# A change to a kernel

A Trainium2 kernel in raw Bass. Each change is traced through the code before it is run; then its result is given, and at the end why.

## The inputs

From the reference program:

~~~python
D_MODEL = 1024
BATCH = 1
SEQ = 1024
DEPTH = 2
N_ATTN_HEADS = 4
QK_NOPE_DIM = 128
QK_ROPE_DIM = 64
QK_HEAD_DIM = QK_NOPE_DIM + QK_ROPE_DIM
V_HEAD_DIM = 128
Q_RANK = 256
KV_RANK = 128
ATTN_WIDTH = N_ATTN_HEADS * V_HEAD_DIM
ROPE_THETA = 10000.0
Q_BLOCK = 128
CONV_CH = 512
CONV_WIDTH = 31
CONV_PAD = CONV_WIDTH // 2
D_MIX = ATTN_WIDTH + CONV_CH
IN_WIDTH = Q_RANK + KV_RANK + QK_ROPE_DIM + 2 * CONV_CH
N_EXPERTS = 16
CAPACITY_FACTOR = 2
EXPERT_FF = 1024
N_MOD = 6
EPS = 1e-6
DEPTH_2 = 1
HG_HEADS = 4
HG_KDIM = 128
HG_VDIM = 128
HG_WIDTH = HG_HEADS * HG_KDIM
CHUNK = 32
LRU_WIDTH = 512
LRU_BLOCKS = 8
LRU_BLOCK_DIM = LRU_WIDTH // LRU_BLOCKS
CONV_WIDTH_2 = 4
LRU_C = 8.0
D_MIX_2 = HG_WIDTH + LRU_WIDTH
D_IN = 4 * HG_WIDTH + 2 * LRU_WIDTH
D_FF = -(-8 * D_MODEL // (3 * 256)) * 256
_drawn_inputs = setup_inputs
def setup_inputs(seed=0):
    out = dict(first_inputs(seed))
    for name, value in second_inputs(seed + 1).items():
        if name != "x":
            out[name + "_2"] = value
    return out
def setup_inputs(seed=0):
    import zlib
    import numpy as np
    out = dict(_drawn_inputs(seed))
    spreads = {}
    factors = {'norm1_g': 4.03,
     'b_ada': 3.274,
     'q_latent_g': 8.0,
     'kv_latent_g': 4.405,
     'q_head_g': 8.0,
     'k_head_g': 8.0,
     'conv_b': 6.992,
     'conv_norm_g': 3.014,
     'conv_norm_b': 8.0,
     'norm2_g': 2.926,
     'mix_norm_w_2': 3.621,
     'hg_norm_w_2': 24.519,
     'lru_ba_2': 47.559,
     'lru_bx_2': 29.464,
     'ffn_norm_w_2': 13.245,
     'final_norm_w_2': 7.475,
     'conv_b_2': 4.688}
    for name, (base, spread) in spreads.items():
        noise = np.random.default_rng([zlib.crc32(name.encode()), seed]).standard_normal(out[name].shape)
        drawn = base * np.exp(spread * noise) if base else spread * noise
        out[name] = __import__('jax').numpy.asarray(drawn.astype(out[name].dtype))
    for name, factor in factors.items():
        out[name] = (out[name] * factor).astype(out[name].dtype)
    return out
~~~

## The kernel

This version passes the check below. Parts that the changes do not touch are left out, as marked.

~~~python
from contextlib import ExitStack, contextmanager
import numpy as np
import concourse.bass as bass
from concourse import mybir
F32 = mybir.dt.float32
F32R = mybir.dt.float32r
I32 = mybir.dt.int32
U32 = mybir.dt.uint32
ALU = mybir.AluOpType
ACT = mybir.ActivationFunctionType
AX = mybir.AxisListType
P = 128
S = 1024
D = 1024
DT = D // P
TB = S // P
HALF = 512
EPS = 1e-6
DEPTH = 2
HEADS = 4
NOPE = 128
ROPE = 64
QK = NOPE + ROPE
VD = 128
Q_RANK = 256
KV_RANK = 128
CONV_CH = 512
CT = CONV_CH // P
TAPS = 31
TAPS_PAD = 32
# ... lines 31 to 37 left out
YW = S + TAPS_PAD
IN_TILES = 12
SCALE = 1.0 / float(np.sqrt(QK))
EXPERTS = 16
# ... lines 42 to 45 left out
RAW = 6
# ... lines 47 to 49 left out
N_MOD = 6
ADA_RING = 8
LATE_RING = 4
LATE_CHUNKS = 4
LO_BUFS = 3
NEXT_RING = 4
CHUNK = 32
# ... lines 57 to 63 left out
FFT = DFF // P
# ... lines 65 to 80 left out
N_LC = _at
# ... lines 82 to 96 left out
    def __init__(self, eng, sem, base=0):
        self.eng, self.sem, self.base, self.n = eng, sem, base, 0
# ... lines 99 to 102 left out
    def wait(self, n=None):
# ... lines 104 to 107 left out
def build(nc, A):
    sem_names = {}
    with ExitStack() as top:
# ... lines 111 to 114 left out
        def sb(name, shape, dt=F32, ctx=top):
            return ctx.enter_context(nc.sbuf_tensor(new_name(name), shape, dt))
        sem_home = [top]
        def sem(name):
            assert name not in sem_names
            sem_names[name] = sem_home[0].enter_context(nc.semaphore(new_name("s_" + name)))
            return sem_names[name]
        @contextmanager
        def own_semaphores():
            before, home = set(sem_names), sem_home[0]
            with ExitStack() as mine:
                sem_home[0] = mine
                yield
                with nc.Block() as block:
                    @block.gpsimd
                    def _(pool):
                        own = sorted(sem_names[name].num for name in sem_names if name not in before)
                        for name in ("ex_gathered", "ex_scattered"):
                            if name in sem_names and name not in before:
                                pool.dma_reset(range(sem_names[name].num, sem_names[name].num + 1))
                        first = 0
                        for at in range(1, len(own) + 1):
                            if at == len(own) or own[at] != own[at - 1] + 1:
                                pool.sem_clear(range(own[first], own[at - 1] + 1))
                                first = at
                for name in set(sem_names) - before:
                    del sem_names[name]
            sem_home[0] = home
        psum = top.enter_context(nc.psum_tensor("psum", [P, 8, HALF], F32))
        def bank(i):
            return psum[:, i, :]
        def banks(i):
            return psum[:, i:i + 2, :].rearrange("p a b -> p (a b)")
# ... lines 148 to 155 left out
        sq_sum = sb("sq_sum", [P, S])
        first_w = sb("first_w", [P, 2, DT, P])
# ... lines 158 to 163 left out
        b_ada = sb("b_ada", [P, DEPTH, N_MOD, DT], F32, first_only)
        c_act = sb("c_act", [P, DT], F32, first_only)
        lcols = sb("lcols", [P, N_LC], F32, first_only)
        def cc(name):
            return const[:, CC[name][0]:CC[name][1]]
        ident, ones = cc("ident"), cc("ones")
# ... lines 170 to 305 left out
        def half_of(n):
            return slice(n * HALF, (n + 1) * HALF)
# ... lines 308 to 333 left out
        def inverse_norms(act, r, out, row, count=D):
# ... lines 335 to 340 left out
        def split_tensors(tag, K, ctx, parts=None):
# ... lines 342 to 347 left out
        def stream_tiles(sp, tiles, w, pairs, between=None):
            for b in range(2):
                sp.wait_ge(w["split"][b], 3)
                sp.dma_start(w["raw"][b][:], tiles(2 + b)).then_inc(w["loaded"][b], 16)
# ... lines 352 to 356 left out
                    sp.dma_start(w["raw"][b][:], tiles(2 * i + b)).then_inc(w["loaded"][b], 16)
# ... lines 358 to 435 left out
        def layer(l):
            with ExitStack() as ctx:
                modl = sb("modl", [P, N_MOD, DT], F32, ctx)
                gain = sb("gain", [P, 2, DT], F32, ctx)
                q_cols = {n: sb(n, [P, HEADS, TB], F32, ctx) for n in ("q_scale", "q_neg")}
                def lc(name):
                    return lcols[:, LC[name][0]:LC[name][1]]
                shift = (modl[:, 0, :], modl[:, 3, :])
                gate = (modl[:, 2, :], modl[:, 5, :])
# ... lines 445 to 475 stand in the diff
                for _ in range(n):
# ... lines 477 to 479 left out
                    acc = mix[:, HEADS + j, :]
                    dve.scalar_tensor_tensor(out=acc, in0=y[:, j, t:t + S], scalar=lc("conv_w")[:, j * TAPS_PAD + t:j * TAPS_PAD + t + 1], in1=acc,
# ... lines 482 to 484 left out
        def project(l, lcols, modl, gain, lc, shift, lat, y, mix, q):
            with ExitStack() as ctx:
# ... lines 487 to 491 left out
                gains, scaled, hi_done, full_done, h_ready, padded = [sem("pr_" + n) for n in (
# ... lines 493 to 500 left out
                with nc.Block() as block:
                    @block.sync
                    def _(sp):
                        tiles = tile_of(A["w_in"])
# ... lines 505 to 516 left out
                    def _(act):
# ... lines 518 to 522 left out
                        for k in range(DT):
# ... lines 524 to 526 left out
                            act.activation(h_hi[:, k, :], h[:, k % 2, :], ACT.Identity, scale=gain[:, 0, k:k + 1],
                                           bias=shift[0][:, k:k + 1]).then_inc(hi_done, 1)
                            act.wait_ge(hi_done, k + 1)
                            act.activation(h[:, k % 2, :], h[:, k % 2, :], ACT.Identity, scale=gain[:, 0, k:k + 1],
                                           bias=shift[0][:, k:k + 1]).then_inc(full_done, 1)
                        for j in range(CT):
                            act.activation(mix[:, HEADS + j, :], zero_row[:], ACT.Identity, scale=1.0,
                                           bias=lc("conv_b")[:, j:j + 1]).then_inc(padded, 1)
# ... lines 535 to 544 left out
                        def root(i, rank):
                            act.wait_ge(lat_summed, i + 1)
                            act.activation(lat_root[:, i, :], lat_sums[:, i * TB:(i + 1) * TB], ACT.Sqrt, bias=EPS,
                                           scale=1.0 / rank).then_inc(lat_rooted, 1)
# ... lines 549 to 719 left out
                            pool.tensor_copy(q["qs_hi"][:, two, :], q_nope[:, two, 0:P]).then_inc(staged[pair], 1)
                            pool.wait_ge(rope_loaded[pair], 64)
                            pool.tensor_copy(q["qs_rope_hi"][:, two, :], q["qs_rope"][:, two, :]).then_inc(staged[pair], 1)
                            pool.wait_ge(staged[pair], 2)
                            pool.tensor_tensor(q["qs_lo"][:, two, :], q_nope[:, two, 0:P], q["qs_hi"][:, two, :].bitcast(F32),
                                               ALU.subtract).then_inc(staged[pair], 1)
                            pool.tensor_tensor(q["qs_rope_lo"][:, two, :], q["qs_rope"][:, two, :], q["qs_rope_hi"][:, two, :].bitcast(F32),
                                               ALU.subtract).then_inc(staged[pair], 1)
# ... lines 728 to 921 left out
        def attend(l, lc, y, mix, q):
            q_nope, q_rope, v = q["q_nope"], q["q_rope"], q["v"]
            k_hi, k_lo, k_parts = q["k_hi"], q["k_lo"], q["k_parts"]
            with ExitStack() as ctx:
# ... lines 926 to 951 left out
                with nc.Block() as block:
# ... lines 953 to 1077 left out
                    def _(dve):
# ... lines 1079 to 1138 left out
                        add_row(CT - 1)
                        normalise(1, g + 3)
                        dve.wait_ge(means, 1)
# ... lines 1142 to 1148 stand in the diff
                mod_acc = [sb(f"lo_mod_acc{i}", [P, D], F32, ctx)[:] for i in range(2)]
                raw = [first_w[:, b, :, :] for b in range(2)] + [sb("lo_raw2", [P, DT, P], F32, ctx)[:]]
# ... lines 1151 to 1153 left out
                names = ("sq", "added", "scaled", "silu", "hi", "lo", "sq_done",
# ... lines 1155 to 1157 left out
                w_in = [sem(f"lo_w_in{b}") for b in range(LO_BUFS)]
# ... lines 1159 to 1162 left out
                def raw_of(n):
                    return raw[n % LO_BUFS] if n else first_out_tile()
                conv_r, r = norm_sems("cn"), norm_sems("lo")
                rows = [mix[:, HEADS + j, :] for j in range(CT)]
                var_bank, sum_bank = 6, 2
                tile_banks = (0, 4, 2)
                tiles = tile_of(A["w_out"])
                assert LATE_RING == HEADS
# ... lines 1171 to 1176 stand in the diff
                assert before_add + sum(tile_steps) == n_steps
                ends = [before_add + sum(tile_steps[:n + 1]) for n in range(DT - 1)]
                with nc.Block() as block:
                    @block.sync
                    def _(sp):
                        def load_tile(n):
                            if n > LO_BUFS:
                                sp.wait_ge(lo_split, n - LO_BUFS + 1)
                            sp.dma_start(raw_of(n), tiles(n + l * DT)).then_inc(w_in[n % LO_BUFS], 16)
                        def load_ada(first, end):
                            for q in range(first, end):
# ... lines 1188 to 1192 left out
                                row = (l * N_MOD + 2 + chunk) * DT + k
                                sp.dma_start(mix[:, q % LATE_RING, :], A["w_ada"][bass.ds(row, 1)].rearrange("a p m -> p (a m)")).then_inc(
# ... lines 1195 to 1200 stand in the diff
                        load_ada(LATE_RING, LATE_RING + before_add)
                        load_tile(2 * LO_BUFS)
# ... lines 1203 to 1211 left out
                    def _(pe):
                        def reduce_mod(c):
                            pe.wait_ge(ada_used, (c + 1) * DT)
                            mod_columns(pe, mod_psum[:, c * DT:(c + 1) * DT], mod_acc[c % 2]).then_inc(reduced, 1)
# ... lines 1216 to 1219 left out
                        for n in range(LO_BUFS):
                            pe.wait_ge(lo_split, n + 1)
                            for k in range(HEADS):
                                pe.wait_ge(lo_done, k + 1)
                                take(n, k)
                                if n == 1 and k == HEADS - 2:
                                    pe.wait_ge(added, CT - 1)
# ... lines 1227 to 1236 left out
                        for n in range(LO_BUFS, DT):
# ... lines 1238 to 1244 left out
                            for c in [c for c in range(1, LATE_CHUNKS) if ends[n - 2] < (c + 1) * DT <= ends[n - 1]]:
                                reduce_mod(c)
                        b = (DT - 1) % LO_BUFS
                        for half in range(2):
                            half_products(pe, tile_banks[b] + half, half, [(w_hi[b][:, k, :], w_lo[b][:, k, :], mix_hi[:, k, :], mix_lo[:, k, :])
                                                                            for k in range(DT)]).then_inc(w_used, 1)
                        last_row_sums(pe, r, sum_bank, sq[:, (DT - 1) % 2, :], x_sq_done, x_sq_added)
                        reduce_mod(LATE_CHUNKS - 1)
                    @block.vector
                    def _(dve):
                        def low_part(k):
                            dve.wait_ge(hi_done, k + 1)
                            dve.tensor_tensor(mix_lo[:, k, :], mix[:, k, :], mix_hi[:, k, :].bitcast(F32),
# ... lines 1258 to 1267 left out
                        def mod_steps(first, end):
                            for q in range(first, end):
# ... lines 1270 to 1273 left out
                                elif chunk >= 2:
                                    dve.wait_ge(reduced, chunk - 1)
                                mod_product(dve, mod_acc[chunk % 2], mix[:, q % LATE_RING, :], k).then_inc(ada_used, 1)
                        def add_square(n):
# ... lines 1278 to 1280 left out
                            dve.tensor_tensor(sq_sum[:], sq[:, 0, :] if n == 1 else sq_sum[:], sq[:, n % 2, :], ALU.add).then_inc(x_sq_added, 1)
# ... lines 1282 to 1292 left out
                        for j in range(CT):
                            dve.tensor_tensor(rows[j], rows[j], acc[:], ALU.mult).then_inc(scaled, 1)
# ... lines 1295 to 1301 left out
                        dve.wait_ge(reduced, 1)
                        dve.tensor_tensor(gate, mod_psum[:, 0:DT], b_ada[:, bass.ds(l, 1), 2, :].rearrange("p l j -> p (l j)"),
                                          ALU.add).then_inc(mods_done, 1)
                        dve.wait_ge(mods_done, 1)
                        for n in range(DT - 1):
# ... lines 1307 to 1309 left out
                            first = ends[n - 1] if n else before_add
# ... lines 1311 to 1318 left out
                            mod_steps(first + 1, ends[n])
                        n, last_banks = DT - 1, tile_banks[(DT - 1) % LO_BUFS]
                        for half in range(2):
                            at = half_of(half)
# ... lines 1323 to 1331 stand in the diff
                            b = n % LO_BUFS
                            if n:
                                act.wait_ge(w_in[b], 16 * (n // LO_BUFS + min(b, 1)))
                            if n >= LO_BUFS:
                                act.wait_ge(w_used, n - LO_BUFS + 1)
                            act.copy(w_hi[b][:], raw_of(n)).then_inc(hi_split, 1)
                        def square(j):
                            if j >= 2:
                                act.wait_ge(added, max(1, j - 2))
                            act.activation(sq[:, j % 2, :], rows[j], ACT.Square).then_inc(sq_done, 1)
                        act.copy(mix_hi[:, 0, :], mix[:, 0, :]).then_inc(hi_done, 1)
                        split_high(0)
                        square(0)
                        for k in range(1, HEADS):
                            act.copy(mix_hi[:, k, :], mix[:, k, :]).then_inc(hi_done, 1)
# ... lines 1347 to 1353 left out
                        for j in range(CT):
                            act.wait_ge(scaled, j + 1)
                            act.activation(rows[j], rows[j], ACT.Silu, scale=lc("conv_g")[:, j:j + 1],
                                           bias=lc("conv_nb")[:, j:j + 1]).then_inc(silu, 1)
                            act.wait_ge(silu, j + 1)
                            act.copy(mix_hi[:, HEADS + j, :], rows[j]).then_inc(hi_done, 1)
# ... lines 1360 to 1368 left out
                        for half in range(2):
# ... lines 1370 to 1376 stand in the diff
                token = sb("slot_token", [P, EXPERTS], F32, ctx)
                with ExitStack() as running:
                    raw = raw + [sb(f"ex_raw{i}", [P, 4, HALF], F32, running)[:] for i in range(len(raw), RAW - 1)]
                    raw.append(first_w[:].rearrange("p b k m -> p (b k m)").rearrange("p (a n) -> p a n", n=HALF))
                    hi, lo = ([sb(f"ex_{n}{i}", [P, 4, HALF], F32R, running) for i in range(SPLIT_EARLY)] for n in ("hi", "lo"))
# ... lines 1382 to 1389 stand in the diff
            sp.wait_ge(w_lo, 1)
# ... lines 1391 to 1408 stand in the diff
                assert CAP == P and S // 2 == HALF
                halves = sb("rt_halves", [P, TB // 2, 2, EXPERTS], F32, ctx)
                def quadrant(q):
                    return slice(q * 2 * EXPERTS, (q + 1) * 2 * EXPERTS)
                assert 4 * 2 * EXPERTS == P
                states = sq_sum[:, 0:HALF]
                per_quadrant = CAP // 4
                best, place = (sq_sum[:, HALF + n * per_quadrant:HALF + (n + 1) * per_quadrant] for n in range(2))
                place = place.bitcast(U32)
                best_row, place_row = (sq_sum[quadrant(0), HALF + n * CAP:HALF + (n + 1) * CAP] for n in range(1, 3))
# ... lines 1419 to 1421 left out
                def best_steps(r):
# ... lines 1423 to 1444 stand in the diff
                    return slice(row, row + 1)
# ... lines 1446 to 1452 stand in the diff
                                    sp.wait_ge(ada_used, q - NEXT_RING + 1)
                                row = nxt * N_MOD * DT + q
                                sp.dma_start(ada[q % NEXT_RING][:], A["w_ada"][bass.ds(row, 1)].rearrange("a p m -> p (a m)")).then_inc(
# ... lines 1456 to 1459 left out
                        for j in range(RAW):
                            if j not in WITH_MIX:
                                load_piece(sp, raw[j], 0, j).then_inc(loaded[j], 16)
                        load_ada(NEXT_RING, NEXT_RING + 2)
                        for t in range(TB):
                            sp.wait_ge(row_copied[t % 2], t // 2 + 1)
                            sp.dma_start(h2_rows[t * P:(t + 1) * P, :], rows[:, t % 2, :]).then_inc(rows_out[t % 2], 16)
                            load_ada(NEXT_RING + 2 + 2 * t, NEXT_RING + 4 + 2 * t)
                        for b in range(2):
# ... lines 1469 to 1485 stand in the diff
                        for blk in range(TB):
                            b = blk % 2
# ... lines 1488 to 1494 stand in the diff
                                for half in range(2):
# ... lines 1496 to 1518 stand in the diff
                                [P, TB // 2, EXPERTS]), ALU.mult).then_inc(aff_done, 1)
                        dve.wait_ge(aff_copied, 1)
# ... lines 1521 to 1533 left out
                        first, take = (pick[:, i, :] for i in range(2))
                        dve.tensor_tensor(slot_gate[:], chosen[:, 1, 0, :], flip_psum[:, 1, 1, :], ALU.max).then_inc(slots_done, 1)
# ... lines 1536 to 1540 left out
                        dve.tensor_copy(slots[:], token[:]).then_inc(slots_done, 1)
# ... lines 1542 to 1552 left out
                    def _(pe):
                        def mod_row_step(q):
                            c, k = divmod(q, DT)
                            pe.wait_ge(ada_in[q % NEXT_RING], 16 * (q // NEXT_RING + 1))
                            for half in range(2):
# ... lines 1558 to 1573 stand in the diff
                        pe.wait_ge(aff_done, 2)
                        for b in range(TB // 2):
# ... lines 1576 to 1581 stand in the diff
                                pe.wait_ge(row_copied[b], blk // 2)
                            for k in range(DT):
                                mm = pe.transpose(banks(2 + 4 * b)[:, k * P:(k + 1) * P], h[:, k, blk * P:(blk + 1) * P], ident)
# ... lines 1585 to 1591 left out
                        pe.transpose(back_psum[:, 2 * EXPERTS:4 * EXPERTS], best_row, both).then_inc(back, 1)
# ... lines 1593 to 1595 left out
                        if n_rows:
                            pe.wait_ge(row_taken, 4)
                            for j in range(DT // 2):
                                mm = pe.transpose(psum[:, cols_bank, j * P:(j + 1) * P], mod_rows[:, j * P:(j + 1) * P], ident)
                            mm.then_inc(mod_turned, 1)
        def expert_pieces(l):
            def load(sp, buf, e, j):
# ... lines 1603 to 1609 stand in the diff
                          for n, early in (("hi", hi), ("lo", lo)))
                xe = sb("xe", [P, D], F32, ctx)
                xe_hi, xe_lo = (sb("xe_" + n, [P, DT, P], F32R, ctx) for n in ("hi", "lo"))
# ... lines 1613 to 1635 left out
                turn_bank = (0, 1)
                hid_bank = (4, 5)
                silu_table = sb("silu_table", [P, 1], F32, ctx)
                def in_bank(i):
                    return bank(i).rearrange("p (k m) -> p k m", m=P)
                def four(b):
                    return slice(4 * b, 4 * b + 4)
                with nc.Block() as block:
# ... lines 1644 to 1775 left out
                    def _(act):
                        def split_hi(e, j):
# ... lines 1778 to 1780 left out
                                act.wait_ge(w_used, n - PARTS + 1)
                            act.copy(hi[j % PARTS][:], raw[j % RAW][:]).then_inc(w_hi, 1)
# ... lines 1783 to 1789 stand in the diff
                        def silu(e, f):
                            act.wait_ge(w_used, PIECES * e + 4 * f + 2)
                            act.activation(act_g[:, f, :], bank(2 * f), ACT.Silu).then_inc(silu_done, 1)
                        def output(e):
                            act.wait_ge(w_used, PIECES * e + PIECES)
                            act.wait_ge(ye_free, e + 1)
                            for o in range(2):
                                act.activation(ye[:, o * HALF:(o + 1) * HALF], bank(6 + o), ACT.Copy,
                                               scale=slot_gate[:, bass.ds(e, 1)]).then_inc(ye_done, 1)
                        def expert(e, more):
                            act.activation(silu_table[:], slot_gate[:, 0:1], ACT.Silu).then_inc(table_set, 1)
# ... lines 1801 to 1821 left out
                        act.wait_ge(w_used, PIECES * EXPERTS)
                        for o in range(2):
                            act.activation(last_hi[:, o * HALF:(o + 1) * HALF], bank(6 + o), ACT.Copy,
                                           scale=slot_gate[:, last:last + 1]).then_inc(last_hi_done, 1)
# ... lines 1826 to 1832 left out
                        for half in range(2):
                            act.wait_ge(x_added, DT + half)
                            act.activation(sq[:, (DT - 1) % 2, half_of(half)], x[:, DT - 1, half_of(half)], ACT.Square).then_inc(sq_done, 1)
                        inverse_norms(act, r, norm_bank, sq_sum)
                    @block.vector
                    def _(dve):
                        def split_lo(e, j):
                            dve.wait_ge(w_hi, PIECES * e + j + 1)
                            dve.tensor_tensor(lo[j % PARTS][:], raw[j % RAW][:], hi[j % PARTS][:].bitcast(F32), ALU.subtract).then_inc(w_lo, 1)
# ... lines 1842 to 1849 stand in the diff
                            dve.tensor_tensor(hid[:, f, :], act_g[:, f, :], bank(2 * f + 1), ALU.mult).then_inc(hid_done, 1)
                        def hidden_lo(e, f):
                            dve.wait_ge(hid_hi_done, 2 * e + f + 1)
                            dve.tensor_tensor(hid_lo[:, four(f), :], in_bank(hid_bank[f]), hid_hi[:, four(f), :].bitcast(F32),
# ... lines 1854 to 1876 left out
                        dve.tensor_scalar(onehot[:], token_row[:], token[:, last:last + 1], None, ALU.is_equal).then_inc(hot, 1)
# ... lines 1878 to 1901 left out
        def second(out):
            def s2(name):
                return scols[:, SC[name][0]:SC[name][1]]
            with ExitStack() as outer:
                parts = {n: [sb(f"w2_{n}{b}", [P, DT, P], F32R, outer) for b in range(2)] for n in ("hi", "lo")}
                with ExitStack() as ctx:
                    mix = sb("mix2", [P, DT, S], F32, ctx)
# ... lines 1909 to 1958 left out
                        tiles = tile_of(A["w_in"])
# ... lines 1960 to 2584 left out
                            sp.dma_start(so["raw"][b][:], tile_of(A["w_gate_up"])(b)).then_inc(next_in[b], 16)
# ... lines 2586 to 3188 left out
    def cols(v, rows=P):
# ... lines 3190 to 3209 left out
    w_in, layer_cols, w_uq, w_uk, w_uv = [], [], [], [], []
# ... lines 3211 to 3215 left out
        latents = [w[:, Q_RANK:o2], rope, rope, w[:, :Q_RANK]]
# ... lines 3217 to 3263 left out
        "w_in": np.concatenate(w_in + [tiles(w2_tiled)]), "w_uq": np.ascontiguousarray(np.stack(w_uq)), "w_uk": np.ascontiguousarray(np.stack(w_uk)),
# ... lines 3265 to 3282 left out
~~~

## The check

Each version is built for the chip and then run in the instruction-level simulator with its race detector on. The run must end, and the outputs must be finite and agree with the reference within bounds. A version can fail by a data race, a semaphore race, a deadlock, NaN or inf, wrong values, a read of memory that it has not written, or a refusal by the build. The simulator fills memory that was never written with NaN and refuses most reads of bytes that still belong to an earlier tile. The race detector takes semaphore waits and drains, with what follows from them, as order. Queue order serves between TensorE's matmuls and transposes, except in the row-tile case below; on another engine it does not order a compute instruction's write after an earlier compute instruction's read, whatever the distance. It also counts as data races, when nothing orders them, two engines on one PSUM bank and 32-partition quadrant, reads included; two matmuls from different row tiles of one tiling mode into one bank and quadrant; and two Pool instructions in which different Q7 cores both read or both write the same 16 partitions, the cores being counted from each operand's start partition. A wait on an engine's compute instruction covers its earlier compute instructions. Most reads of SBUF or PSUM bytes last written under another tensor's name are refused, padding included.

## Change 1, to the kernel above

~~~diff
--- before.py
+++ after.py
@@ -445,31 +445,33 @@
                 mix = sb("mix", [P, DT, S], F32, ctx)
                 assert CT == HEADS == 4
                 raw = [mix[:, row:row + 2, :].rearrange("p a (b n) -> p (a b) n", n=HALF) for row in (HEADS, HEADS + 2, 0, 2)]
-                with ExitStack() as mixing:
-                    mixing.enter_context(own_semaphores())
-                    with ExitStack() as before:
-                        y = sb("y", [P, CT, YW], F32, before)
-                        latents = before.enter_context(ExitStack())
-                        lat = sb("lat", [P, 4, S], F32, latents)
-                        first_flat = first_w[:].rearrange("p b k m -> p (b k m)")
-                        q_weights = {"w_uq": first_flat[:, 0:12 * P], "w_k": first_flat[:, 12 * P:16 * P]}
-                        project(l, lcols, modl, gain, lc, shift, lat, y, mix, q_weights)
-                        latents.close()
-                        q = {"k_hi": sb("k_hi", [P, HEADS, S], F32R, before)}
-                        q.update({n: sb(n, s, F32, before) for n, s in (
-                            ("q_nope", [P, HEADS, S]), ("q_rope", [P, HEADS // 2, S]), ("v", [P, TB, HEADS * VD]))})
-                        q.update(q_cols)
-                        q.update(q_weights)
-                        with ExitStack() as whole:
-                            q.update({n: sb(n, [P, HEADS, S], F32, whole) for n in ("k_nope", "k_rope")})
-                        q.update({n: sb(n, [P, HEADS, S], F32R, before) for n in ("k_lo", "k_parts")})
-                        q.update({n: sb(n, [P, HEADS, P], F32R, before) for n in ("qs_hi", "qs_lo", "qs_rope_hi", "qs_rope_lo")})
-                        q["qs_rope"] = sb("qs_rope", [P, HEADS, P], F32, before)
-                        heads(l, lc, lat, q, y, mix)
-                        attend(l, lc, y, mix, q)
-                    conv_norm_and_mix(l, lc, mix, gate[0], modl, raw)
-                with own_semaphores():
-                    experts_part(l, lc, modl, gain, shift[1], gate[1], raw)
+                with ExitStack() as routing:
+                    with ExitStack() as mixing:
+                        mixing.enter_context(own_semaphores())
+                        with ExitStack() as before:
+                            y = sb("y", [P, CT, YW], F32, before)
+                            latents = before.enter_context(ExitStack())
+                            lat = sb("lat", [P, 4, S], F32, latents)
+                            first_flat = first_w[:].rearrange("p b k m -> p (b k m)")
+                            q_weights = {"w_uq": first_flat[:, 0:12 * P], "w_k": first_flat[:, 12 * P:16 * P]}
+                            project(l, lcols, modl, gain, lc, shift, lat, y, mix, q_weights)
+                            latents.close()
+                            q = {"k_hi": sb("k_hi", [P, HEADS, S], F32R, before)}
+                            q.update({n: sb(n, s, F32, before) for n, s in (
+                                ("q_nope", [P, HEADS, S]), ("q_rope", [P, HEADS // 2, S]), ("v", [P, TB, HEADS * VD]))})
+                            q.update(q_cols)
+                            q.update(q_weights)
+                            with ExitStack() as whole:
+                                q.update({n: sb(n, [P, HEADS, S], F32, whole) for n in ("k_nope", "k_rope")})
+                            q.update({n: sb(n, [P, HEADS, S], F32R, before) for n in ("k_lo", "k_parts")})
+                            q.update({n: sb(n, [P, HEADS, P], F32R, before) for n in ("qs_hi", "qs_lo", "qs_rope_hi", "qs_rope_lo")})
+                            q["qs_rope"] = sb("qs_rope", [P, HEADS, P], F32, before)
+                            heads(l, lc, lat, q, y, mix)
+                            attend(l, lc, y, mix, q)
+                        router = {n: sb("rt_" + n, [P, DT, EXPERTS], F32, routing) for n in ("w_r", "w_gained")}
+                        conv_norm_and_mix(l, lc, mix, gate[0], modl, raw, gain, router)
+                    with own_semaphores():
+                        experts_part(l, lc, modl, gain, shift[1], gate[1], raw, router)
         def conv_taps(dve, lc, y, mix, step, done):
             at = [done]
             def more(n):
@@ -1142,7 +1144,7 @@
                         for j in range(CT):
                             dve.scalar_tensor_tensor(out=rows[j], in0=banks(2 * mean_slot), scalar=-1.0 / CONV_CH, in1=rows[j],
                                                      op0=ALU.mult, op1=ALU.add).then_inc(centred, 1)
-        def conv_norm_and_mix(l, lc, mix, gate, modl, pieces_raw):
+        def conv_norm_and_mix(l, lc, mix, gate, modl, pieces_raw, gain, router):
             with ExitStack() as ctx:
                 sq = sb("cn_sq", [P, 2, S], F32, ctx)
                 acc = sb("cn_acc", [P, S], F32, ctx)
@@ -1171,6 +1173,7 @@
                 mod_psum = psum[:, 7, 0:LATE_CHUNKS * DT]
                 ada_in = [sem(f"lo_ada_in{i}") for i in range(LATE_RING)]
                 ada_used, reduced, mods_done = sem("lo_ada_used"), sem("lo_reduced"), sem("lo_mods_done")
+                router_in, router_gained = sem("lo_router_in"), sem("lo_router_gained")
                 n_steps = LATE_CHUNKS * DT
                 before_add = DT
                 tile_steps = [1, 1, 1, 5, 5, 5, 6]
@@ -1195,6 +1198,8 @@
                                     ada_in[q % LATE_RING], 16)
                         for n in range(1, LO_BUFS):
                             load_tile(n)
+                        sp.dma_start(router["w_r"][:], A["w_router"][bass.ds(l, 1)].rearrange("a (k p) e -> p (a k) e", p=P)).then_inc(
+                            router_in, 16)
                         load_ada(0, LATE_RING)
                         for n in range(LO_BUFS, 2 * LO_BUFS):
                             load_tile(n)
@@ -1323,9 +1328,19 @@
                             dve.wait_ge(w_used, DT + half)
                             dve.scalar_tensor_tensor(out=x[:, n, at], in0=bank(last_banks + half), scalar=gate[:, n:n + 1],
                                                      in1=x[:, n, at], op0=ALU.mult, op1=ALU.add).then_inc(x_added, 1)
+                        dve.wait_ge(reduced, LATE_CHUNKS - 1)
+                        dve.tensor_tensor(modl[:, 3:5, :], mod_psum[:, DT:3 * DT].rearrange("p (n j) -> p n j", j=DT),
+                                          b_ada[:, bass.ds(l, 1), 3:5, :].rearrange("p l n j -> p (l n) j"), ALU.add).then_inc(mods_done, 1)
+                        dve.wait_ge(mods_done, 2)
+                        dve.scalar_tensor_tensor(out=gain[:, 1, :], in0=modl[:, 4, :], scalar=1.0, in1=lc("norm2"),
+                                                 op0=ALU.add, op1=ALU.mult).then_inc(router_gained, 1)
+                        dve.wait_ge(router_in, 16)
+                        dve.wait_ge(router_gained, 1)
+                        dve.tensor_tensor(router["w_gained"][:], router["w_r"][:], gain[:, 1, :].unsqueeze(2).to_broadcast([P, DT, EXPERTS]),
+                                          ALU.mult).then_inc(router_gained, 1)
                         dve.wait_ge(reduced, LATE_CHUNKS)
-                        dve.tensor_tensor(modl[:, 3:N_MOD, :], mod_psum[:, DT:4 * DT].rearrange("p (n j) -> p n j", j=DT),
-                                          b_ada[:, bass.ds(l, 1), 3:N_MOD, :].rearrange("p l n j -> p (l n) j"), ALU.add).then_inc(mods_done, 1)
+                        dve.tensor_tensor(modl[:, 5, :], mod_psum[:, 3 * DT:4 * DT], b_ada[:, bass.ds(l, 1), 5, :].rearrange("p l j -> p (l j)"),
+                                          ALU.add).then_inc(mods_done, 1)
                     @block.scalar
                     def _(act):
                         def split_high(n):
@@ -1370,7 +1385,7 @@
                             act.wait_ge(x_added, DT + half)
                             act.activation(sq[:, (DT - 1) % 2, half_of(half)], x[:, DT - 1, half_of(half)], ACT.Square).then_inc(x_sq_done, 1)
                         inverse_norms(act, r, sum_bank, sq_sum)
-        def experts_part(l, lc, modl, gain, shift, gate, raw):
+        def experts_part(l, lc, modl, gain, shift, gate, raw, router):
             with ExitStack() as ctx:
                 slots = sb("slots", [P, EXPERTS], U32, ctx)
                 slot_gate = sb("slot_gate", [P, EXPERTS], F32, ctx)
@@ -1382,8 +1397,8 @@
                     loaded = [sem(f"ex_loaded{i}") for i in range(RAW)]
                     w_hi, w_lo = sem("ex_w_hi"), sem("ex_w_lo")
                     pieces = (expert_pieces(l), raw, hi, lo, loaded, w_hi, w_lo)
-                    route(l, lc, modl, gain, shift, slots, slot_gate, token, pieces)
-                    run_experts(l, slots, slot_gate, token, gate, pieces)
+                    route(l, gain, shift, slots, slot_gate, token, pieces, router)
+                    run_experts(l, slots, slot_gate, token, gate, shift, pieces)
         def load_ahead(sp, e, j, pieces):
             load_piece, raw, _, _, loaded, _, w_lo = pieces
             split = sp.snap(sp.to_reg(PIECES * e + j + 1))
@@ -1391,18 +1406,21 @@
             sp.wait_ge(w_lo, split)
             ahead = j + RAW
             load_piece(sp, raw[j % RAW], e + ahead // PIECES, ahead % PIECES).then_inc(loaded[j % RAW], 16)
-        def route(l, lc, modl, gain, shift, slots, slot_gate, token, pieces):
+        def route(l, gain, shift, slots, slot_gate, token, pieces, router):
             load_piece, raw, hi, lo, loaded, w_hi, w_lo = pieces
             with ExitStack() as ctx:
                 h = sb("rt_h", [P, DT, S], F32, ctx)
                 rows = sb("rt_rows", [P, 2, D], F32, ctx)
-                w_r = sb("w_r", [P, DT, EXPERTS], F32, ctx)
+                w_r, w_gained = router["w_r"], router["w_gained"]
                 ada = [sb(f"rt_ada{i}", [P, D], F32, ctx) for i in range(NEXT_RING)]
                 mod_rows = ada[0][:, 0:HALF]
                 nxt = l + 1
                 n_rows = 2 * DT if nxt < DEPTH else 0
-                logit_rows = [slice(32 * half, 32 * half + EXPERTS) for half in range(2)]
-                both_logits = slice(0, 32 + EXPERTS)
+                def logit_rows(odd, half):
+                    row = 32 * (2 * odd + half)
+                    return slice(row, row + EXPERTS)
+                all_logits = slice(0, 96 + EXPERTS)
+                rstd_cols = sb("rt_rstd_cols", [P, TB], F32, ctx)
                 logit = sq_sum[:, 0:HALF]
                 aff = sb("aff", [P, TB, EXPERTS], F32, ctx)
                 stat = sb("rt_stat", [P, 3, TB], F32, ctx)
@@ -1423,22 +1441,23 @@
                     return 2 * r + r // 4 + 1
                 chosen = sb("chosen", [P, 2, 2, EXPERTS], F32, ctx)
                 pick = sb("rt_pick", [P, 2, EXPERTS], F32, ctx)
-                gains = sem("rt_gains")
-                names = ("w_in", "scaled", "h_ready", "logits", "logit_copied", "turned", "soft", "exp_done", "aff_done",
+                names = ("rstd_turned", "rstd_copied", "shifted", "h_ready", "logits", "logit_copied", "turned", "soft", "exp_done", "aff_done",
                          "aff_turned", "aff_copied", "step", "place_done", "back", "chosen", "flipped", "slots_done")
-                (w_in, scaled, h_ready, logits, logit_copied, turned, soft, exp_done, aff_done, aff_turned, aff_copied, step,
+                (rstd_turned, rstd_copied, shifted, h_ready, logits, logit_copied, turned, soft, exp_done, aff_done, aff_turned, aff_copied, step,
                  place_done, back, chosen_done, flipped, slots_done) = [sem("rt_" + n) for n in names]
                 row_turned = [sem(f"rt_row_turned{b}") for b in range(2)]
                 row_copied = [sem(f"rt_row_copied{b}") for b in range(2)]
                 rows_out = [sem(f"rt_rows_out{b}") for b in range(2)]
+                stat_done = sem("rt_stat_done")
                 ada_in = [sem(f"rt_ada_in{i}") for i in range(NEXT_RING)]
                 ada_used, row_taken, mod_turned, mod_done = [sem("rt_" + n) for n in (
                     "ada_used", "mod_row_taken", "mod_turned", "mod_done")]
                 mod_bank, cols_bank, back_psum = 5, 1, psum[:, 0, 0:4 * EXPERTS]
                 flip_psum = psum[:, 4, 0:4 * EXPERTS].rearrange("p (a b e) -> p a b e", a=2, b=2)
-                turned_logits = psum[:, 4, 0:HALF // 2].rearrange("p (b x) -> p b x", b=TB // 2)
-                soft_psum = psum[:, 4, 0:HALF // 2].rearrange("p (b h z e) -> p h b z e", b=TB // 2, h=2, e=EXPERTS)[:, :, :, 0, :]
-                by_half = lambda t: t.rearrange("p (h b) -> p h b", h=2)
+                turned_logits = psum[:, 4, :].rearrange("p (b x) -> p b x", b=TB // 2)
+                even_logits, odd_logits = (psum[:, 4, :].rearrange("p (b r h z e) -> p r h b z e", b=TB // 2, r=2, h=2, e=EXPERTS)[
+                    :, odd, :, :, 0, :] for odd in range(2))
+                bias_psum, rstd_psum = psum[:, 1, 0:EXPERTS], psum[:, 1, EXPERTS:EXPERTS + TB]
                 aff_halves = aff[:].rearrange("p (h b) e -> p h b e", h=2)
                 def mod_row(c, half):
                     row = 32 * (2 * c + half)
@@ -1446,7 +1465,6 @@
                 with nc.Block() as block:
                     @block.sync
                     def _(sp):
-                        sp.dma_start(w_r[:], A["w_router"][bass.ds(l, 1)].rearrange("a (k p) e -> p (a k) e", p=P)).then_inc(w_in, 16)
                         def load_ada(first, end):
                             for q in range(min(first, n_rows), min(end, n_rows)):
                                 if q >= NEXT_RING:
@@ -1469,17 +1487,20 @@
                             sp.wait_ge(rows_out[b], 16 * TB // 2)
                     @block.scalar
                     def _(act):
-                        act.wait_ge(gains, 2)
-                        for k in range(DT):
-                            act.wait_ge(scaled, k + 1)
-                            act.activation(h[:, k, :], h[:, k, :], ACT.Identity, scale=gain[:, 1, k:k + 1],
-                                           bias=shift[:, k:k + 1]).then_inc(h_ready, 1)
+                        def gained(first, end):
+                            for k in range(first, end):
+                                act.activation(h[:, k, :], x[:, k, :], ACT.Copy, scale=gain[:, 1, k:k + 1]).then_inc(h_ready, 1)
+                        gained(0, 4)
                         act.wait_ge(logits, 1)
-                        act.copy(logit[logit_rows[0], :], bank(0)[logit_rows[0], :]).then_inc(logit_copied, 1)
-                        act.wait_ge(soft, 2)
+                        act.copy(logit[all_logits, :], bank(0)[all_logits, :]).then_inc(logit_copied, 1)
+                        gained(4, 5)
+                        act.wait_ge(soft, 5)
                         act.activation(aff[:], aff[:], ACT.Exp).then_inc(exp_done, 1)
+                        gained(5, 6)
                         act.wait_ge(aff_turned, 1)
                         act.copy(states[quadrant(0), :], bank(0)[0:2 * EXPERTS, :]).then_inc(aff_copied, 1)
+                        gained(6, DT)
+                        act.wait_ge(rstd_copied, 1)
                         for j in range(SPLIT_EARLY):
                             act.wait_ge(loaded[j], 16)
                             act.copy(hi[j][:], raw[j][:]).then_inc(w_hi, 1)
@@ -1488,7 +1509,7 @@
                             act.wait_ge(row_turned[b], blk // 2 + 1)
                             if blk >= 2:
                                 act.wait_ge(rows_out[b], 16 * (blk // 2))
-                            act.copy(rows[:, b, :], banks(2 + 4 * b)).then_inc(row_copied[b], 1)
+                            act.activation(rows[:, b, :], banks(2 + 4 * b), ACT.Copy, scale=rstd_cols[:, blk:blk + 1]).then_inc(row_copied[b], 1)
                         if n_rows:
                             act.wait_ge(ada_used, n_rows)
                             for c in range(2):
@@ -1496,23 +1517,27 @@
                                     act.copy(mod_rows[mod_row(c, half), :], bank(mod_bank)[mod_row(c, half), :]).then_inc(row_taken, 1)
                     @block.vector
                     def _(dve):
-                        dve.tensor_scalar(gain[:, 1, :], modl[:, 4, :], 1.0, None, ALU.add).then_inc(gains, 1)
-                        dve.wait_ge(gains, 1)
-                        dve.tensor_tensor(gain[:, 1, :], gain[:, 1, :], lc("norm2"), ALU.mult).then_inc(gains, 1)
-                        for k in range(DT):
-                            dve.tensor_tensor(h[:, k, :], x[:, k, :], sq_sum[:], ALU.mult).then_inc(scaled, 1)
-                        dve.wait_ge(logits, 1)
-                        dve.tensor_copy(logit[logit_rows[1], :], bank(1)[logit_rows[1], :]).then_inc(logit_copied, 1)
+                        dve.wait_ge(rstd_turned, 1)
+                        dve.tensor_copy(rstd_cols[:], rstd_psum).then_inc(rstd_copied, 1)
                         dve.wait_ge(turned, 1)
-                        dve.tensor_reduce(by_half(stat[:, 0, :]), soft_psum, AX.X, ALU.max).then_inc(soft, 1)
+                        dve.tensor_copy(aff_halves, even_logits).then_inc(soft, 1)
                         dve.wait_ge(soft, 1)
-                        dve.tensor_tensor(aff_halves, soft_psum, by_half(stat[:, 0, :]).unsqueeze(3).to_broadcast(
-                            [P, 2, TB // 2, EXPERTS]), ALU.subtract).then_inc(soft, 1)
+                        dve.tensor_tensor(aff_halves, odd_logits, aff_halves, ALU.add).then_inc(soft, 1)
+                        dve.wait_ge(soft, 2)
+                        dve.wait_ge(rstd_copied, 1)
+                        dve.tensor_tensor(aff[:], aff[:], rstd_cols[:].unsqueeze(2).to_broadcast([P, TB, EXPERTS]), ALU.mult).then_inc(soft, 1)
+                        dve.wait_ge(soft, 3)
+                        dve.wait_ge(shifted, 1)
+                        dve.tensor_tensor(aff[:], aff[:], bias_psum.unsqueeze(1).to_broadcast([P, TB, EXPERTS]), ALU.add).then_inc(soft, 1)
+                        dve.wait_ge(soft, 4)
+                        dve.tensor_reduce(stat[:, 0, :], aff[:], AX.X, ALU.max).then_inc(stat_done, 1)
+                        dve.wait_ge(stat_done, 1)
+                        dve.tensor_tensor(aff[:], aff[:], stat[:, 0, :].unsqueeze(2).to_broadcast([P, TB, EXPERTS]), ALU.subtract).then_inc(soft, 1)
                         dve.wait_ge(exp_done, 1)
-                        dve.tensor_reduce(stat[:, 1, :], aff[:], AX.X, ALU.add).then_inc(soft, 1)
-                        dve.wait_ge(soft, 3)
-                        dve.reciprocal(stat[:, 2, :], stat[:, 1, :]).then_inc(soft, 1)
-                        dve.wait_ge(soft, 4)
+                        dve.tensor_reduce(stat[:, 1, :], aff[:], AX.X, ALU.add).then_inc(stat_done, 1)
+                        dve.wait_ge(stat_done, 2)
+                        dve.reciprocal(stat[:, 2, :], stat[:, 1, :]).then_inc(stat_done, 1)
+                        dve.wait_ge(stat_done, 3)
                         for half in range(2):
                             blocks = slice(half * TB // 2, (half + 1) * TB // 2)
                             dve.tensor_tensor(halves[:, :, half, :], aff[:, blocks, :], stat[:, 2, blocks].unsqueeze(2).to_broadcast(
@@ -1558,16 +1583,21 @@
                                 mm = pe.matmul(bank(mod_bank)[mod_row(c, half), :], c_act[:, k:k + 1],
                                                ada[q % NEXT_RING][:, half_of(half)], start=k == 0, stop=k == DT - 1)
                             mm.then_inc(ada_used, 1)
-                        pe.wait_ge(w_in, 16)
+                        for b in range(TB):
+                            mm = pe.transpose(rstd_psum[:, b:b + 1], sq_sum[0:1, b * P:(b + 1) * P], ident[0:1, 0:1])
+                        mm.then_inc(rstd_turned, 1)
+                        for k in range(0, DT, 2):
+                            for odd in range(2):
+                                for half in range(2):
+                                    mm = pe.matmul(bank(0)[logit_rows(odd, half), :], w_gained[:, k + odd, :], x[:, k + odd, half_of(half)],
+                                                   start=k == 0, stop=k == DT - 2)
+                        mm.then_inc(logits, 1)
                         for k in range(DT):
-                            pe.wait_ge(h_ready, k + 1)
-                            for half in range(2):
-                                mm = pe.matmul(bank(half)[logit_rows[half], :], w_r[:, k, :], h[:, k, half_of(half)],
-                                               start=k == 0, stop=k == DT - 1)
-                        mm.then_inc(logits, 1)
-                        pe.wait_ge(logit_copied, 2)
+                            mm = pe.matmul(bias_psum, shift[:, k:k + 1].to_broadcast([P, P]), w_r[:, k, :], start=k == 0, stop=k == DT - 1)
+                        mm.then_inc(shifted, 1)
+                        pe.wait_ge(logit_copied, 1)
                         for b in range(TB // 2):
-                            mm = pe.transpose(turned_logits[:, b, both_logits], logit[both_logits, b * P:(b + 1) * P], ident[both_logits, both_logits])
+                            mm = pe.transpose(turned_logits[:, b, all_logits], logit[all_logits, b * P:(b + 1) * P], ident[all_logits, all_logits])
                         mm.then_inc(turned, 1)
                         for q in range(min(2, n_rows)):
                             mod_row_step(q)
@@ -1576,6 +1606,7 @@
                             mm = pe.transpose(bank(0)[0:2 * EXPERTS, b * P:(b + 1) * P], halves[:, b, :, :].rearrange("p h e -> p (h e)"),
                                               ident)
                         mm.then_inc(aff_turned, 1)
+                        pe.wait_ge(h_ready, DT)
                         for blk in range(TB):
                             b = blk % 2
                             if blk >= 2:
@@ -1603,7 +1634,7 @@
                 one = A["w_experts"][bass.ds((l * EXPERTS + e) * PIECES + j, 1), :, :]
                 return sp.dma_start(buf[:], one.rearrange("a p (k n) -> p (a k) n", n=HALF))
             return load
-        def run_experts(l, slots, slot_gate, token, gate, pieces):
+        def run_experts(l, slots, slot_gate, token, gate, shift, pieces):
             _, raw, hi, lo, loaded, w_hi, w_lo = pieces
             with ExitStack() as ctx:
                 hi, lo = (early + [sb(f"ex_{n}{i}", [P, 4, HALF], F32R, ctx) for i in range(SPLIT_EARLY, PARTS)]
@@ -1783,7 +1814,10 @@
                         def rows_hi(e):
                             for b in range(2):
                                 act.wait_ge(xe_turned, 2 * e + b + 1)
-                                act.copy(xe_hi[:, four(b), :], in_bank(turn_bank[b])).then_inc(xe_hi_done, 1)
+                                for k in range(4):
+                                    hi_part = act.activation(xe_hi[:, 4 * b + k, :], in_bank(turn_bank[b])[:, k, :], ACT.Identity, scale=1.0,
+                                                             bias=shift[:, 4 * b + k:4 * b + k + 1])
+                                hi_part.then_inc(xe_hi_done, 1)
                         def hidden_hi(e, f):
                             act.wait_ge(hid_turned, 2 * e + f + 1)
                             act.copy(hid_hi[:, four(f), :], in_bank(hid_bank[f])).then_inc(hid_hi_done, 1)
@@ -1842,8 +1876,12 @@
                         def rows_lo(e):
                             for b in range(2):
                                 dve.wait_ge(xe_hi_done, 2 * e + b + 1)
-                                dve.tensor_tensor(xe_lo[:, four(b), :], in_bank(turn_bank[b]), xe_hi[:, four(b), :].bitcast(F32),
-                                                  ALU.subtract).then_inc(xe_lo_done, 1)
+                                for k in range(4):
+                                    at = 4 * b + k
+                                    lo_part = dve.scalar_tensor_tensor(out=xe_lo[:, at, :], in0=in_bank(turn_bank[b])[:, k, :],
+                                                                       scalar=shift[:, at:at + 1], in1=xe_hi[:, at, :].bitcast(F32),
+                                                                       op0=ALU.add, op1=ALU.subtract)
+                                lo_part.then_inc(xe_lo_done, 1)
                         def hidden(e, f):
                             dve.wait_ge(silu_done, 2 * e + f + 1)
                             dve.wait_ge(w_used, PIECES * e + 4 * f + 4)
~~~

### Trace

1. The hunks in order.
- layer: new stack `routing` around `mixing`; `rt_w_r`, `rt_w_gained` [128, 8, 16] fp32 allocated on `routing`.
- conv_norm_and_mix: semaphores `router_in`, `router_gained`; a DMA into `w_r`; the `modl` add split into rows 3:5 and row 5, reading `mod_psum` in bank 7; `gain[:, 1]` and `w_gained` computed there.
- experts_part, route, run_experts: new arguments.
- route names: four `logit_rows` at partitions 0, 32, 64, 96; `all_logits` 0:112; `rstd_cols`; `bias_psum`, `rstd_psum` in bank 1; `turned_logits` fills bank 4.
- route sync: the `w_r` load is removed.
- route scalar: `h = x * gain`; one copy of bank 0; row copies scaled by `rstd_cols`.
- route vector: the `gains` and `scaled` work is removed; softmax rebuilt on `soft`, `stat_done`.
- route tensor: eight one-row transposes, logits from `x`, bias matmuls.
- run_experts: `shift` added in `rows_hi` and `rows_lo`.

2. Lifetime of the router tensors. They are entered on `routing` after `before` has closed, and `mixing` holds only semaphores, so SBUF tensors are still freed in stack order. Each is 8 × 16 × 4 = 512 bytes a partition; the total cannot be formed from the printed lines. `w_r` is written by the new DMA and read after `dve.wait_ge(router_in, 16)`. `w_gained` is written after `router_gained` reaches 1, which covers the `gain` write. Both are first written under their own names.

3. Does the early `modl[:, 3:5]` read meet a TensorE write in bank 7? `n_steps` = 32, `before_add` = 8, `ends` = [9, 10, 11, 16, 21, 26, 32]. In the tensor loop, n = 5 gives 16 < 16 false for c = 1; n = 4 gives `ends[2]` = 11 < 16 <= 16, so c = 1 runs there. n = 6 gives 21 < 24 <= 26, so c = 2 runs. n = 7 gives 26 < 32 <= 32, but `range(1, LATE_CHUNKS)` includes c = 3, so `reduce_mod(3)` would run there if the loop body reaches it.

4. That count disagrees with the trailing `reduce_mod(LATE_CHUNKS - 1)`. Resolving it: `tile_steps` sums to 1+1+1+5+5+5+6 = 24, so the cumulative ends are 9, 10, 11, 16, 21, 26, 32 at indices 0 to 6, and n = 7 uses `ends[5]` = 26 and `ends[6]` = 32. The last tile is handled separately by `half_products` with `b = (DT - 1) % LO_BUFS`; the lines 1238 to 1244 that treat n = 7 in the loop are left out. On the printed order, the trailing `reduce_mod(3)` follows the two `half_products` of the last tile and `last_row_sums`, and writes `mod_psum[:, 24:32]` in bank 7.

5. What orders that write against the new read? The vector read of `mod_psum[:, DT:3 * DT]` waits `reduced >= 3` and follows `dve.wait_ge(w_used, DT + half)`. The trailing `reduce_mod(3)` waits `ada_used >= 32`, met before the last vector loop. It follows `last_row_sums(pe, r, sum_bank, ..., x_sq_done, x_sq_added)`, whose body is left out. `x_sq_done` comes from squares that wait `x_added >= DT + half`, incremented by the vector instruction just before the new read, not by the read. So the write is ordered after the `x_added` instruction and nothing printed orders it after the read: `mods_done` and `router_gained` have no printed tensor waiter. In the other direction, `reduced >= 3` covers chunks 0 to 2 only, if chunk 3 is reduced once at the end. The old code waited `reduced >= 4` before its only late read.

6. Do disjoint columns save it? The Trainium skill, PSUM — Partial Sum Buffer, states that two engines on one bank and quadrant collide even at disjoint columns. The read covers columns 8:24 of all 128 partitions, the write columns 24:32 of bank 7; the body of `mod_columns` is left out, but any quadrant it writes is one the read covers. This is an unordered vector read against a TensorE write in one bank and quadrant, in layer 0, in the block before `route`. It counts as a data race.

7. Route, bank 1. TensorE writes `rstd_psum` (columns 16:24), increments `rstd_turned`, issues 16 logit matmuls into bank 0, then 8 matmuls into `bias_psum` (bank 1, columns 0:16, 128 partitions). The vector copy `tensor_copy(rstd_cols[:], rstd_psum)` waits only `rstd_turned >= 1`. Between `mm.then_inc(rstd_turned, 1)` and the bias matmuls the tensor queue has no wait; its next wait is `logit_copied`, after them. `rstd_copied` is awaited by vector and scalar only. Neither side orders the other, on all four quadrants: a second race, fully in printed lines and certain if the block is reached.

8. Route, `sq_sum`. `logit` is `sq_sum[:, 0:HALF]`, and the transposes read `sq_sum[0:1, ...]`. The scalar copy waits `logits >= 1`, incremented by a later TensorE instruction, which covers the transposes. That one closes.

9. Route, bank 0. The four groups start at k = 0 in quadrants 0, 1, 2, 3, 16 partitions each, all with 128 contraction rows; groups in different quadrants are independent, and k = 6 stops them. The copy reads partitions 0:112, which includes 16:32, 48:64 and 80:96, not written by these matmuls; they hold earlier contents of the same `psum` tensor and land in columns with z = 1, while only z = 0 is read. Bank 4 splits as 4 × 2 × 2 × 2 × 16 = 512 columns, matching row 32 × (2·odd + half).

10. Semaphore counts. `soft` goes 1 copy, 2 add, 3 scale, 4 bias, 5 subtract; scalar waits for 5. `stat_done` goes 1, 2, 3, each awaited before use. `h_ready` reaches 4, 5, 6, 8; `gained(6, DT)` follows `aff_turned`, which TensorE increments before `pe.wait_ge(h_ready, DT)`, so no cycle forms. Each vector operation takes at most one PSUM tensor input.

11. Values. Logits become rstd × (x · gain·w) + shift · w, the same sum as before. Rows lose `shift` and regain it in `rows_hi`; `rows_lo` forms (psum + shift) − hi. The increment on the fourth instruction covers the three before it. The stationary operand `shift[:, k:k + 1].to_broadcast([P, P])` has a zero column step; on whether a matmul takes that, the Trainium skill does not say beyond a step range for fast weight load that includes zero, so no refusal follows from it.

12. Weighing. Met first is the bank 7 overlap of steps 5 and 6, which depends in part on omitted helper bodies. The bank 1 overlap of step 7 rests on printed lines alone and holds on every schedule. Both are PSUM bank conflicts between TensorE and VectorE. A build refusal of the broadcast operand is the lesser alternative. The forecast is a data race.

Verdict before the run: it fails with a data race (chance of passing: 5 in 100).

### Result

The version failed with a data race.

~~~text
PsumBankConflict: PSUM bank conflict (core 0): PE WRITE(psum) and the earlier DVE READ(psum) both use PSUM bank 7, partitions 0-31, and nothing orders them: the earlier instruction is DVE instruction #419 and engine PE is only synchronized with DVE instructions through #418.
Prior Instruction I-3328 : DVE TensorTensor wait:S[s_lo_reduced]>=3 out=[dt.float32@modl_set+24:[[48, 128], [1, 16]]] in=[dt.float32@psum_set+3592:[[4096, 128], [1, 16]], dt.float32@b_ada_set+24:[[96, 128], [1, 16]]] op=AluOpType.add  update:S[s_lo_mods_done]++1
Current Instruction I-3140 :  PE Matmult wait:S[s_lo_ada_used]>=32 out=[dt.float32@psum_set+3608:[[4096, 128], [1, 1]]] in=[dt.float32@const_set+128:[[601, 128], [1, 1]], dt.float32@lo_mod_acc1_set:[[1024, 128], [1, 128]]] start_tensor_calc=True stop_tensor_calc=True tile_size=(128, 128) tile_position=(0, 0) 
~~~

## Trying a fix

Steps 5 and 6 found this: the message's DVE add, waiting `s_lo_reduced` >= 3, reads bank 7, and the PE matmul, waiting `s_lo_ada_used` >= 32, is `reduce_mod(LATE_CHUNKS - 1)`. TensorE must await that read's `mods_done`. Step 7's bank 1 overlap likewise needs TensorE to await `rstd_copied`.

~~~diff
--- before.py
+++ after.py
@@ -1255,4 +1255,5 @@
                                                                             for k in range(DT)]).then_inc(w_used, 1)
                         last_row_sums(pe, r, sum_bank, sq[:, (DT - 1) % 2, :], x_sq_done, x_sq_added)
+                        pe.wait_ge(mods_done, 2)
                         reduce_mod(LATE_CHUNKS - 1)
                     @block.vector
@@ -1593,4 +1594,5 @@
                                                    start=k == 0, stop=k == DT - 2)
                         mm.then_inc(logits, 1)
+                        pe.wait_ge(rstd_copied, 1)
                         for k in range(DT):
                             mm = pe.matmul(bias_psum, shift[:, k:k + 1].to_broadcast([P, P]), w_r[:, k, :], start=k == 0, stop=k == DT - 1)
~~~

`mods_done` reaches 2 at the bank 7 read, which needs only chunks 0 to 2 and the last tile's products, all issued earlier by TensorE. `rstd_copied` needs only the transposes. Neither wait closes a cycle, and the third `mods_done` increment follows chunk 3. What remains is a fault hidden later in `route` or `run_experts`, or router rounding that moves a token choice. These weigh less than the repair, so passing is likely. Chance of passing: 80 in 100.

The patched version passed the check.

The run confirms that the patched version builds and passes with both waits; it was not run on a chip. The wait on `mods_done` cures the reported fault and the change stays whole. It gives up the overlap of the last reduction with the new read. The wait on `rstd_copied` gives up the overlap of the bias matmuls with the small copy. No run tested that hunk alone, so its need is not proven by a run. Waiting for `LATE_CHUNKS` reductions before the read would also order it, but would lose the early gains.

## Why change 1 failed

The rule comes from the check: two engines on one PSUM bank and quadrant need an order, reads included. The Trainium skill, PSUM — Partial Sum Buffer, agrees and states that such an overlap raises a hardware error and corrupts reads even at disjoint columns, so a run on a chip is at risk of that error and of wrong values whenever the two overlap in time. Before the change, the single late add waited `reduced >= LATE_CHUNKS`, so it followed all four reductions.

The trace in hindsight. The forecast was right. Steps 5 and 6 decided it. Steps 4 and 5 rested on left-out lines; the message settles that a matmul of the last reduction is not ordered after the read. Step 7's conflict in bank 1 follows from printed lines, but the failing run stopped before it and the patched version orders it, so no run reported it. The broadcast operand of step 11 builds and passes in the patched version.

To carry over. When a PSUM read is moved ahead of the last producer by lowering its wait count, check whether a later matmul still writes the same bank and quadrant, at any columns, and whether a wait orders that matmul after the read, on the read's own increment or on one that follows it.
